# A change to a kernel

A Trainium2 kernel in raw Bass. Each change is traced through the code before it is run; then its result is given, and at the end why.

## The inputs

From the reference program:

~~~python
D_MODEL = 1024
BATCH = 1
SEQ = 1024
DEPTH = 2
DEC_BATCH = 8
DEC_SEQ = 1
PAST_LEN = 4096
PAGE_SIZE = 128
HEAD_DIM = 64
A_WIDTH = D_MODEL // 2
CONV_W = 3
B_HEADS = (D_MODEL // 2) // HEAD_DIM
B_KV_HEADS = 2
SWA_WINDOW = 128
C_WIDTH = D_MODEL // 2
POOL_WINDOWS = (2, 4, 8, 16)
POOL_GROUPS = len(POOL_WINDOWS)
POOL_GC = C_WIDTH // POOL_GROUPS
POOL_PAD = max(POOL_WINDOWS) - 1
D_HEADS = (D_MODEL // 2) // HEAD_DIM
DIL_PATTERNS = ((128, 1), (512, 4), (2048, 16))
DIL_MAX_WINDOW = max(w for w, _ in DIL_PATTERNS)
MEM_LEN = 256
CA_HEADS = 4
CA_HEAD_DIM = D_MODEL // CA_HEADS
FFN_HIDDEN = -(-8 * D_MODEL // (3 * 256)) * 256
N_EVEN = (DEPTH + 1) // 2
N_ODD = DEPTH // 2
EVEN_IN = 3 * A_WIDTH + (B_HEADS + 2 * B_KV_HEADS) * HEAD_DIM
EVEN_SPLITS = (A_WIDTH, 2 * A_WIDTH, 3 * A_WIDTH, 3 * A_WIDTH + B_HEADS * HEAD_DIM,
               3 * A_WIDTH + (B_HEADS + B_KV_HEADS) * HEAD_DIM)
EVEN_MIX = A_WIDTH + B_HEADS * HEAD_DIM
RMS_EPS = 1e-6
~~~

The reference program's inputs, by name, type and shape:

~~~text
x_prompt: float32 [1, 1024, 1024]
x_sample: float32 [8, 1, 1024]
mem_prompt: float32 [1, 256, 1024]
cache_conv: float32 [1, 8, 2, 512]
cache_swa_k: float32 [1, 8, 128, 2, 64]
cache_swa_v: float32 [1, 8, 128, 2, 64]
state_pool: float32 [1, 8, 15, 512]
cache_dil_k: float32 [1, 8, 2048, 8, 64]
cache_dil_v: float32 [1, 8, 2048, 8, 64]
cache_mem_k: float32 [2, 8, 256, 4, 256]
cache_mem_v: float32 [2, 8, 256, 4, 256]
norm_mix: float32 [2, 1024]
norm_ca: float32 [2, 1024]
norm_mem: float32 [2, 1024]
norm_ffn: float32 [2, 1024]
norm_final: float32 [1024]
w_in_even: float32 [1, 1024, 2304]
conv_w: float32 [1, 3, 512]
sinks: float32 [1, 8]
w_out_even: float32 [1, 1024, 1024]
w_in_odd: float32 [1, 1024, 2048]
pool_w: float32 [1, 4, 128, 128]
pool_scale: float32 [1, 512]
w_out_odd: float32 [1, 1024, 1024]
w_ca_q: float32 [2, 1024, 1024]
w_ca_kv: float32 [2, 1024, 2048]
w_ca_o: float32 [2, 1024, 1024]
w_ffn_in: float32 [2, 1024, 5632]
w_ffn_out: float32 [2, 2816, 1024]
~~~

## The kernel

This version passes the check below. Parts that the changes do not touch are left out, as marked.

~~~python
from contextlib import ExitStack
import numpy as np
import concourse.bass as bass
from concourse import mybir
F32 = mybir.dt.float32
F32R = mybir.dt.float32r
ALU = mybir.AluOpType
ACT = mybir.ActivationFunctionType
AX_X = mybir.AxisListType.X
P = 128
D = 1024
SEQ = 1024
BATCH_S = 8
TOK = SEQ + BATCH_S
CH = D // P
TILE = TOK // 3
# ... lines 17 to 20 left out
HALF = TOK // 2
PART = HALF // 2
# ... lines 23 to 71 left out
PRODUCTS = ("B11", "T2", "B21", "T3", "T1", "T4", "B22")
# ... lines 73 to 77 left out
LO_ORDER = [(kp, name) for kp in (0, 1) for name in PRODUCTS] + [
    (2, "T2"), (2, "B11"), (2, "B21"), (3, "B11"), (3, "B21"), (3, "T2"), (2, "T1"), (3, "T1"), (2, "T3"), (3, "T3"),
    (2, "B22"), (3, "B22"), (2, "T4"), (3, "T4")]
FIRST_ORDER = (0, 2, 1, 4, 3, 6, 5)
FIRST_BANKS = {0: (7, 0), 2: (1, 2), 1: (3, 4), 4: (5, 6), 3: (3, 4), 6: (7, 0), 5: (3, 4)}
# ... lines 83 to 89 stand in the diff
DOWN_BANKS = (((0, 1), (2, 7)), ((3, 4), (5, 6)))
DOWN_SPLITS = [(name, kp) for name in PRODUCTS for kp in (0, 1)]
HID_SLOT = {"B11": 0, "B12": 1, "B21": 2, "B22": 3}
T_SLOT = {"T1": 0, "T2": 1, "T3": 2, "T4": 3}
HID_STORES = 16 * (2 * (FFN_STEPS - 1) + 1)
AHEAD_SLOTS = {4: 2, 5: 1, 6: 1, 7: 2, 8: 1, 9: 1, 10: 2, 11: 1, 12: 1, 13: 2}
def down_banks(u, b):
    return DOWN_BANKS[(b % 2) ^ u]
def closing(k):
    return next(c for c in CLOSING if c >= k)
def tile_plan(name):
    three = lambda who: [(b, who) for b in range(3)]
# ... lines 102 to 132 left out
PER_TILE = {"squared": 1, "added": 1, "hi_ready": 1, "lo_ready": 1}
PER_NORM = {"zeroed": 1, "summed": 3, "rooted": 3, "rsqrted": 3}
MEM_NORM = {"mem_squared": 2, "mem_added": 3, "mem_summed": 1, "mem_rooted": 1, "mem_rsqrted": 1, "mem_hi": 2, "mem_lo": 2}
def phases():
    out = []
    tiles = lambda n, events=PER_TILE: {e: n * k for e, k in events.items()}
    out.append(("into_mix0", 1, 0, tiles(3 * CH) | {"added": 9}))
    for l in range(2):
# ... lines 141 to 157 left out
        out.append((f"norm_ca{l}", 1, 0, PER_NORM | MEM_NORM))
        out.append((f"crosspre{l}", 1, 1, {}))
        for h in range(CA_HEADS):
            out.append((f"cross{l}_{h}", 1, 6 if h < CA_HEADS - 1 else 5,
# ... lines 162 to 169 stand in the diff
                                "hi_split": 0, "hi_cast": 7 * pairs, "half_split": 0, "unit_started": 0}
        out.append((f"ffnpre{l}", 1, 2, paired(1) | gates | {"gate_ready": 4}))
        out.append((f"ffn{l}", FFN_STEPS - 1, 4, paired(2) | gates | {"hid_done": 3, "joined": 4}))
        out.append((f"ffnlast{l}", 1, 2, paired(1) | {"hid_done": 3}))
# ... lines 174 to 184 left out
            events |= {"tile_done": len(plan), "freed_dve": len(plan)}
# ... lines 186 to 189 left out
PHASES = phases()
# ... lines 191 to 193 left out
def at(event, phase, turn=0, k=0):
    base = CREDIT.get(event, 0)
    for name, turns, _, events in PHASES:
        per = events.get(event, 0)
        if name == phase:
            return turn * per + (base + k)
        base += turns * per
    raise KeyError(phase)
# ... lines 202 to 219 left out
    before = [j for j in range(p - 1, -1, -1) if plan[j][0] == bank]
# ... lines 221 to 228 left out
def pairs_ahead(phase, turn=0):
    units = {name: n for name, _, n, _ in PHASES}
    ahead = sum(turns * units for name, turns, units, _ in PHASES[:[p[0] for p in PHASES].index(phase)])
# ... lines 232 to 243 left out
def groups(kind, emptying=False):
# ... lines 245 to 255 left out
def pipeline(kind, emptying=False):
# ... lines 257 to 268 left out
def heads_view(buf, kind, job, rows=P):
# ... lines 270 to 273 left out
def slot_value(layer, crossing, turn, part=0):
    base, per = (0, 1) if layer == 0 else (8, 1) if crossing else (4, 2)
    return turn * (16 * per) + 16 * (base + part + 1)
def stored_before(layer, crossing, turn, part=0):
# ... lines 278 to 288 left out
def program(nc, dram):
    ctx = ExitStack()
    with ctx:
# ... lines 292 to 314 left out
        rs = place("rs", [P, TOK])
# ... lines 316 to 318 left out
        places = {}
        def over(*items, start=None):
            at_, out = start or region, []
            for name, shape, dt in items:
                places[name] = at_
                out.append(place(name, shape, dt, offset=at_))
                at_ += -(-int(np.prod(shape[1:])) * 4 // 32) * 32
            return out
# ... lines 327 to 355 left out
        g_hi, g_lo, mem_hi, mem_lo, ptc, qdc = over(
# ... lines 357 to 361 left out
        ones = over(("ones", [P, P], F32), start=places["qdc"])[0]
# ... lines 363 to 371 left out
        hid_hi, hid_lo, gate, c23, c2_early = over(
            ("hid_hi", [P, 2, TOK], F32R), ("hid_lo", [P, 2, TOK], F32R), ("gate", [P, 2, TOK], F32),
            ("c23", [P, 20, HALF], F32R), ("c2_early", [P, 8, HALF], F32R))
        c0, c1, w_sum, rs_ca = over_h(
# ... lines 376 to 384 left out
        y_split = [over((f"y{n}", [P, 2, 2, 7, HALF], F32R), start=places[at_])[0] for n, at_ in enumerate(("c0", "c23"))]
        y_val = [over((f"y{n}_val", [P, 2, 2, 7, HALF], F32), start=places[at_])[0] for n, at_ in enumerate(("c0", "c23"))]
        hid_last = over(("hid_last", [P, 2, TOK], F32), start=places["c23"])[0]
        hid_spill = nc.dram_tensor("hid_spill", (FFN_STEPS, P, 4, HALF), F32, kind="Internal").ap()
# ... lines 389 to 395 stand in the diff
            ("pool_hist", [P, 4, BATCH_S, POOL_PAD], F32), ("pool_w", [P, 4, P], F32), ("pool_rcp", [P, 4, 16], F32),
            ("pool_gain", [P, 4], F32), start=places["sq_all"] + 4 * CH * TOK)
        diagonal, root_cols, inv_cols = over(
            ("diagonal", [P, 3, TILE], F32), ("root_cols", [P, 3, 4], F32), ("inv_cols", [P, 3, 4], F32), start=places["gate"])
        def combination(kind, kp, name):
# ... lines 401 to 406 left out
            else:
                split_, value, key = c23, c23_val, (kp, name, part)
                n = 2 * FREED_FIRST.index(key) if key in FREED_FIRST else 2 * FREED_LAST.index(key) + 1
            return (value if kind in ("val", "above") else split_)[:, n, :]
        lin3 = ctx.enter_context(nc.psum_tensor("linear", [P, 4 * 512], F32))
        lin = [lin3[:, 512 * i:512 * i + 512] for i in range(3)]
        ps_s = ctx.enter_context(nc.psum_tensor("ps_scores", [P, 1024], F32))
        ps_t = ctx.enter_context(nc.psum_tensor("ps_turned", [P, 1024], F32))
        ps_o = lin3[:, 1536:2048]
        score_banks = {"mem": [(ps_s[:, :], ps_s[:, 512:1024]), (lin3[:, 0:1024], lin3[:, 512:1024])]}
        score_banks["swa"] = [(ps_s[:, 0:512], ps_s[:, 512:1024]), (ps_t[:, 512:1024], lin3[:, 1024:1536])]
        sq_banks = [ps_t[:, 512:1024], ps_o[:, :]]
# ... lines 419 to 425 stand in the diff
        sem = {n: ctx.enter_context(nc.semaphore(n)) for n in names}
        gate_sem = {n: ctx.enter_context(nc.semaphore(f"passed_{n}")) for n in ("pe", "act", "dve", "pool")}
        dve_step = ctx.enter_context(nc.semaphore("dve_step"))
        landed = [ctx.enter_context(nc.semaphore(f"unit_landed{i}")) for i in range(2)]
        loads = {n: ctx.enter_context(nc.semaphore(f"load_{n}")) for n in
                 ("x00", "x01", "x1", "x2", "gains", "consts", "att0", "pool1", "att1", "mem0", "mem1", "k_slot", "v_slot", "mask1")}
        consts_set = ctx.enter_context(nc.semaphore("consts_set"))
# ... lines 433 to 438 stand in the diff
        INTO = {}
        for l in range(2):
            INTO |= {f"out{l}": (GAINS.index(f"ca{l}"), g_hi, g_lo), f"caout{l}": (GAINS.index(f"ffn{l}"), None, None),
                     f"into_mix{l}": (GAINS.index(f"mix{l}"), h_hi, h_lo)}
        TILE_COLUMNS = [(t, j, o, min(P, b - o), 2 * t + j if j < 2 else 6 + t)
                        for t, (a, b) in enumerate(TILES) for j, o in enumerate(range(a, b, P))]
        @block.sync
        def _(sp):
            sp.dma_start(gains[:], dram["gains"]).then_inc(loads["gains"], 16)
            def unit_in(n, s, buf):
                sp.dma_start(buf, dram["w"][bass.ds(n, 1)].rearrange("a p n -> p (a n)")).then_inc(landed[s], 16)
            def pairs_in(start, end):
                with sp.Fori(0, end - start) as i:
                    for s in range(2):
                        sp.wait_ge(sem["unit_split"], 2 * i + (2 * start + s + 1))
                        unit_in(2 * i + (2 * start + s), s, w_raw[:, s, :])
            def pair_in(i, first, buf):
                sp.wait_ge(sem["unit_split"], 2 * i + (2 * first + 1))
                unit_in(2 * i + 2 * first, 0, w_raw[:, 0, :])
                unit_in(2 * i + (2 * first + 1), 1, buf)
            done = 0
            for l in range(2):
# ... lines 461 to 467 stand in the diff
                pair_in(0, end - 1, w_more[:, :])
                done = end
            pairs_in(done, N_UNITS // 2)
            for t, (a, b) in enumerate(TILES):
                for half in range(2):
                    sp.wait_ge(sem["answered"], at("answered", "norm_final", 0, 2 * t + half + 1))
                    c = slice(4 * half, 4 * half + 4)
                    sp.dma_start(dram["y"][:, c, a:b], answer[:, c, a:b]).then_inc(stored["y"], 16)
            sp.wait_ge(stored["past"], 32)
        @block.gpsimd
        def _(pool):
# ... lines 479 to 484 left out
            def high(out, src):
                pool.tensor_scalar(out, src, 1.0, 0.0, ALU.mult, ALU.add).then_inc(sem["hi_split"], 1)
            def low(out, src, hi, event):
                return pool.tensor_tensor(out, src, hi.bitcast(F32), ALU.subtract).then_inc(sem[event], 1)
            def plain(ahead, started, his, product=None):
                for s in range(2):
                    pool.wait_ge(landed[s], 16 * ahead + 16)
# ... lines 492 to 508 left out
            def pair(l, ph, i, m, second=w_raw[:, 1, :]):
# ... lines 510 to 515 left out
                def summed(n):
# ... lines 517 to 570 left out
                        pool.wait_ge(sem["added"], at("added", "into_final", 0, (CH - 1) * t + n - 1))
                    pool.sem_inc(gate_sem["pool"], 1)
                    pool.tensor_tensor(rs[:, a:b], sq_all[:, 0, a:b] if n == 1 else rs[:, a:b], sq_all[:, n, a:b], ALU.add
                                       ).then_inc(sem["added"], 1)
        @block.tensor
        def _(pe):
            def past_waits():
                pe.sem_inc(gate_sem["pe"], 1)
            def sums(t, value, banks=sum_banks):
                a, b = TILES[t]
                pe.wait_ge(sem["added"], value)
                pe.matmul(banks[t][:, 0:b - a], ones[:], rs[:, a:b], start=True, stop=True).then_inc(sem["summed"], 1)
# ... lines 583 to 586 left out
                pe.wait_ge(sem["freed_dve"], at("freed_dve", phase))
# ... lines 588 to 602 left out
                mm.then_inc(sem["tile_done"], 1)
# ... lines 604 to 610 left out
                        pe.wait_ge(sem["freed_dve"], bank_wait(phase, 0, t)[1])
# ... lines 612 to 772 left out
            def ca_out(l):
                ph, source = f"caout{l}", f"casplit{l}"
# ... lines 775 to 812 left out
                    pe.wait_ge(sem["freed_dve"], at("freed_dve", ph, 0, 7))
# ... lines 814 to 818 left out
                    pe.wait_ge(sem["freed_dve"], at("freed_dve", ph, 0, 9))
# ... lines 820 to 838 left out
                            pe.wait_ge(sem["freed_dve"], bank_wait(ph, 0, 9)[1])
# ... lines 840 to 848 left out
                            mm.then_inc(sem["tile_done"], 1)
# ... lines 850 to 863 left out
            def ffn(l):
                def first_pair(ph, source):
                    norm = f"norm_ffn{l}"
                    def bank_free(b, t):
                        done = at("freed_dve", ph)
                        if b == 0:
                            pe.wait_ge(sem["freed_dve"], done - 2)
                        elif b == 2:
                            pe.wait_ge(sem["freed_dve"], done - 1 + t)
                        elif b == 4:
                            pe.wait_ge(sem["added"], at("added", source, 3, 4))
                        elif b in (3, 6, 5):
                            pe.wait_ge(sem["freed_dve"], done + 2 * FIRST_READS.index({3: 1, 6: 0, 5: 3}[b]) + t + 1)
                    for b, part in FIRST_STEPS:
                        name = PRODUCTS[b]
                        if part == 0:
                            pe.wait_ge(sem["block_split"], at("block_split", ph, 0, FIRST_ORDER.index(b) + 1))
# ... lines 881 to 888 stand in the diff
                                tokens = slice(PART * t, PART * t + PART)
                                hi, lo = combination("hi", kp, name)[:, tokens], combination("lo", kp, name)[:, tokens]
                                place_ = FIRST_SLOT[b]
                                c = slice(512 * (place_ % 2) + P * kp, 512 * (place_ % 2) + P * kp + P)
                                for j, (w, a) in enumerate(((w_hi, hi), (w_hi, lo), (w_lo, hi))):
                                    mm = pe.matmul(lin[FIRST_BANKS[b][t]][:, 0:PART], w[:, place_ // 2, c], a,
                                                   start=(b in FIRST_OPENING and kp == 0 and j == 0),
                                                   stop=(kp == CH // 2 - 1 and j == 2), skip_group_check=True)
                                    if t == 0 and kp == 0 and j == 0:
# ... lines 898 to 918 stand in the diff
                        if j == 0:
                            pe.wait_ge(sem["diagonal"], at("diagonal", f"norm_ffn{l}", 0, t + 1))
                        c = slice(P * j, P * j + m)
                        mm = pe.matmul(ffn_spread_banks[t][:, c], ones[0:m, :], diagonal_ffn[0:m, t, c], start=True, stop=True)
                        if j == 2:
                            mm.then_inc(sem["spread_out"], 1)
                def pair(ph, i, m, p):
                    for b, name in enumerate(PRODUCTS):
                        pe.wait_ge(sem["block_split"], at("block_split", ph, i, 7 * m + b + 1))
                        for t in range(2):
# ... lines 929 to 932 left out
                                pe.wait_ge(sem["freed_dve"], at("freed_dve", ph, i, back[bank]))
                            else:
                                pe.wait_ge(sem["freed_dve"], bank_wait(ph, i, p)[1])
# ... lines 936 to 945 left out
                            mm.then_inc(sem["tile_done"], 1)
# ... lines 947 to 954 left out
                            pe.wait_ge(sem["freed_dve"], at("freed_dve", ph, g, before))
# ... lines 956 to 969 left out
                            mm.then_inc(sem["tile_done"], 1)
# ... lines 971 to 973 left out
                        pe.wait_ge(sem["freed_dve"], at("freed_dve", ph, 0, (-3, -3, -2)[p]))
                    else:
                        pe.wait_ge(sem["freed_dve"], bank_wait(ph, 0, p)[1])
# ... lines 977 to 994 left out
                    pe.wait_ge(sem["added"], at("added", "into_final", 0, (CH - 1) * (t + 1)))
# ... lines 996 to 999 left out
                    mm.then_inc(sem["summed"], 1)
                def spread_inverse(t):
                    pe.wait_ge(sem["diagonal"], at("diagonal", "norm_final", 0, t + 1))
# ... lines 1003 to 1005 left out
                    mm.then_inc(sem["spread_out"], 1)
                first_pair(f"ffnpre{l}", f"caout{l}")
                pe.wait_ge(sem["rsqrted"], at("rsqrted", f"norm_ffn{l}", 0, 3))
# ... lines 1009 to 1050 left out
                        pe.wait_ge(sem["freed_dve"], at("freed_dve", "att0", i, 3))
# ... lines 1052 to 1098 left out
                        pe.wait_ge(sem["freed_dve"], at("freed_dve", ph, 0, 3 if i == PAIRS - 1 else 5 if k == 0 else 6))
# ... lines 1100 to 1171 left out
            for i in range(PAIRS):
# ... lines 1173 to 1177 left out
                def key(position):
# ... lines 1179 to 1212 left out
                if i + 1 in Q_AHEAD:
                    ahead = f"att1_{i + 1}"
# ... lines 1215 to 1227 left out
        def _(act):
            def past_waits():
                act.sem_inc(gate_sem["act"], 1)
            def copy(out, in_, **kw):
                return act.activation(out, in_, ACT.Copy, **kw)
            def root(name, t, banks=sum_banks):
                a, b = TILES[t]
                act.wait_ge(sem["summed"], at("summed", name, 0, t + 1))
                act.activation(rs[:, a:b], banks[t][:, 0:b - a], ACT.Sqrt, bias=eps[:, 0:1], scale=1.0 / D
                               ).then_inc(sem["rooted"], 1)
# ... lines 1238 to 1245 left out
                    act.wait_ge(sem["added"], at("added", source, turn, k - 1))
# ... lines 1247 to 1253 left out
                    act.wait_ge(sem["freed_dve"], at("freed_dve", phase, i, p + 1))
# ... lines 1255 to 1261 left out
                act.wait_ge(sem["freed_dve"], at("freed_dve", phase))
                act.wait_ge(sem["tile_done"], at("tile_done", phase))
# ... lines 1264 to 1349 left out
            def cross(l):
# ... lines 1351 to 1358 left out
                for h in range(CA_HEADS):
                    ph = f"cross{l}_{h}"
                    act.wait_ge(sem["tile_done"], at("tile_done", ph, 0, 1))
# ... lines 1362 to 1364 left out
                    act.wait_ge(sem["freed_dve"], at("freed_dve", ph, 0, 4))
                    act.dma_start(dram["mem_k"][l, h].rearrange("p c n -> p (c n)"), kc[:, :, :].rearrange("p c n -> p (c n)")).then_inc(stored["k"], 16)
                    def values_turned():
                        act.wait_ge(sem["freed_dve"], at("freed_dve", ph, 0, 9))
# ... lines 1369 to 1371 left out
                        copy(vnatc[:, :, :], ps_t[:, 512:1024].rearrange("p (m d) -> p m d", m=2)).then_inc(sem["v_ready"], 1)
# ... lines 1373 to 1375 left out
                    def sooner(n):
                        if h == CA_HEADS - 1:
                            past_waits()
                            high_piece(mixc, g_hi, *SOONER[n])
                    if h == CA_HEADS - 1:
                        act.wait_ge(sem["tile_done"], at("tile_done", ph, 0, 7))
                        for n in range(4):
                            sooner(n)
                    attention(ph, 0, "mem", mixc, 2 * h, p_c, ptc, psc, drawnc[h], values=(kv_slotc[:, :], dram["mem_cache_v"][l, h]),
                              ahead={("T", 0): values_turned, ("V", 1): lambda: sooner(4), ("V", 2): lambda: sooner(5),
# ... lines 1386 to 1388 left out
                def high(kp, *names):
                    for name in names:
                        copy(combination("hi", kp, name), combination("val", kp, name)).then_inc(sem["combo_hi"], 1)
                def made(n):
                    act.wait_ge(sem["t_made"], at("t_made", f"norm_ffn{l}", 0, n))
                def square(i, p):
                    act.wait_ge(sem["freed_dve"], at("freed_dve", f"caout{l}", i, p + 1))
                    u, t = (p % 2, p // 2) if i == 3 else (p // 3, p % 3)
                    follow(f"caout{l}", i, p, slice(2 * i + u, 2 * i + u + 1), *TILES[t], banks=ca_sq_banks,
                           sq=sq_last[:, p - 4, :] if i == 3 and p > 3 else None)
# ... lines 1399 to 1404 stand in the diff
                made(26)
                high(2, "B11")
# ... lines 1407 to 1410 left out
                first_cast(l, 0)
                first_cast(l, 2)
                square(3, 4)
# ... lines 1414 to 1420 stand in the diff
                copy(combination("hi", 3, "T1"), hid_val[:, 1, 0:HALF]).then_inc(sem["combo_hi"], 1)
                first_cast(l, 3)
                high(2, "T3")
                made(35)
                high(3, "T3")
                first_cast(l, 6)
# ... lines 1427 to 1436 stand in the diff
                mm.then_inc(sem["rooted"], 1)
            def first_roots(l, ahead):
                ph = f"norm_ffn{l}"
                act.wait_ge(sem["col_inverted"], at("col_inverted", ph, 0, 1))
                for t, j, o, m, n in TILE_COLUMNS:
# ... lines 1442 to 1455 stand in the diff
                    act.wait_ge(landed[0], 16 * pairs_ahead(ph) + 16)
                    act.wait_ge(sem["unit_started"], at("unit_started", ph))
                else:
                    act.wait_ge(sem["w_summed"], at("w_summed", ph, 0, {1: 2, 4: 2, 3: 3, 5: 3, 6: 4}[b]))
                    act.wait_ge(sem["product_started"], at("product_started", ph, 0, {1: 1, 4: 1, 3: 3, 5: 3, 6: 5}[b]))
                past_waits()
                copy(w_hi[:, place_ // 2, 512 * (place_ % 2):512 * (place_ % 2) + 512], block_of[b]).then_inc(sem["hi_cast"], 1)
            def ffn(l):
                quarters = [(0, slice(0, HALF)), (1, slice(HALF, TOK)), (1, slice(0, HALF)), (0, slice(HALF, TOK))]
                def gates(ph, i, p, first, ahead, order=quarters):
                    for n, (c, half) in enumerate(order):
# ... lines 1467 to 1469 left out
                            act.wait_ge(sem["freed_dve"], at("freed_dve", ph, i, p + 6))
                        else:
                            act.wait_ge(sem["gate_ready"], at("gate_ready", ph, i, n + (first or 0)))
                        act.activation(gate[:, c, half], gate[:, c, half], ACT.Silu).then_inc(sem["gated"], 1)
                def store(ph, i, step, event, buf, to, n):
                    act.wait_ge(sem[event], at(event, ph, i, n))
                    past_waits()
                    act.dma_start(to[bass.ds(step, 1)].rearrange("a p s n -> p (a s n)"), buf).then_inc(stored["hid"], 16)
                def hid_high(n):
                    c, half = quarters[n]
                    copy(hid_hi[:, c, half], hid_last[:, c, half]).then_inc(sem["hid_hi"], 1)
# ... lines 1481 to 1587 left out
                act.wait_ge(sem["tile_done"], at("tile_done", ph))
                def added(t, n):
                    act.wait_ge(sem["freed_dve"], at("freed_dve", ph, 0, CH * t + n + 1))
# ... lines 1591 to 1611 left out
                    act.wait_ge(sem["summed"], at("summed", "norm_final", 0, t + 1))
# ... lines 1613 to 1616 left out
                    mm.then_inc(sem["rooted"], 1)
                def diagonals(t):
                    act.wait_ge(sem["rsqrted"], at("rsqrted", "norm_final", 0, t + 1))
# ... lines 1620 to 1623 left out
                    mm.then_inc(sem["diagonal"], 1)
# ... lines 1625 to 1672 left out
            act.wait_ge(sem["freed_dve"], at("freed_dve", "kv0", 0, 6))
# ... lines 1674 to 1678 left out
                    act.wait_ge(sem["freed_dve"], at("freed_dve", "att0", i, 9))
# ... lines 1680 to 1686 left out
                        act.wait_ge(sem["tile_done"], at("tile_done", "att0", PAIRS - 1, 10 + t))
                        act.wait_ge(sem["freed_dve"], at("freed_dve", "att0", PAIRS - 1, 10 + t))
# ... lines 1689 to 1698 left out
                act.wait_ge(sem["freed_dve"], at("freed_dve", f"split{l}"))
# ... lines 1700 to 1730 left out
                act.wait_ge(sem["freed_dve"], at("freed_dve", "pool1", 0, 3 * g + 3))
# ... lines 1732 to 1767 left out
                        act.wait_ge(sem["tile_done"], at("tile_done", ph, 0, 6))
# ... lines 1769 to 1773 left out
                            act.wait_ge(sem["freed_dve"], at("freed_dve", ph, 0, 9))
# ... lines 1775 to 1807 left out
            act.wait_ge(sem["freed_dve"], at("freed_dve", "att1pre", 0, 3))
# ... lines 1809 to 1819 left out
                act.wait_ge(sem["freed_dve"], at("freed_dve", ph, 0, 6))
# ... lines 1821 to 1841 left out
        def _(dve):
            steps = [0]
            def past_waits():
                dve.sem_inc(gate_sem["dve"], 1)
            def zero(name, value=0.0):
                dve.memset(ones[:], 1.0)
                dve.memset(rs[:], value).then_inc(sem["zeroed"], 1)
                dve.wait_ge(sem["zeroed"], at("zeroed", name, 0, 1))
# ... lines 1850 to 1852 left out
                    dve.wait_ge(sem["added"], at("added", source, turn, o - chain + 1))
# ... lines 1854 to 1856 left out
                                  ).then_inc(sem["added"], 1)
# ... lines 1858 to 1865 left out
                dve.wait_ge(sem["rooted"], at("rooted", name, 0, t + 1))
                dve.reciprocal(rs[:, a:b], rs[:, a:b]).then_inc(sem["rsqrted"], 1)
                dve.wait_ge(sem["rsqrted"], at("rsqrted", name, 0, t + 1))
# ... lines 1869 to 1878 left out
                dve.wait_ge(sem["tile_done"], at("tile_done", phase, turn, p + 1))
                dve.tensor_tensor(out, lin[tile_plan(phase)[p][0]][:, 0:w], factor, ALU.mult).then_inc(sem["freed_dve"], 1)
# ... lines 1881 to 2011 left out
            def combine(l):
                ph, source = f"norm_ffn{l}", f"caout{l}"
# ... lines 2014 to 2027 left out
                def low(kp, name, src=None):
                    assert LO_ORDER[lows[0]] == (kp, name)
                    lows[0] += 1
                    dve.wait_ge(sem["combo_hi"], at("combo_hi", ph, 0, lows[0]))
                    dve.tensor_tensor(combination("lo", kp, name), combination("val", kp, name) if src is None else src,
                                      combination("hi", kp, name).bitcast(F32), ALU.subtract).then_inc(sem["combo_lo"], 1)
# ... lines 2034 to 2121 left out
                dve.wait_ge(sem["freed_dve"], at("freed_dve", source, 3, 5))
# ... lines 2123 to 2126 left out
                dve.wait_ge(sem["tile_done"], at("tile_done", source, 3, 6))
# ... lines 2128 to 2130 left out
                dve.tensor_tensor(difference, b12, combination("val", 3, "B11"), ALU.subtract).then_inc(sem["t_made"], 1)
# ... lines 2132 to 2134 left out
                dve.wait_ge(sem["freed_dve"], at("freed_dve", source, 3, 6))
# ... lines 2136 to 2139 left out
                dve.tensor_tensor(combination("val", 3, "T2"), combination("val", 3, "B22"), difference, ALU.subtract
                                  ).then_inc(sem["t_made"], 1)
# ... lines 2142 to 2145 left out
                dve.tensor_tensor(combination("val", 3, "T3"), combination("val", 3, "B22"), b12, ALU.subtract
                                  ).then_inc(sem["t_made"], 1)
                low(3, "T2")
                low(2, "T1")
# ... lines 2150 to 2156 stand in the diff
                value(2, "B22", "B22")
# ... lines 2158 to 2187 stand in the diff
                regate(f"ffnpre{l}", 0, 1, FIRST_QUARTERS)
                first_read(l, 5)
                scaled(3, 3, 5)
                assert count[0] == MADE and lows[0] == len(LO_ORDER)
            FIRST, SECOND = slice(0, HALF), slice(HALF, TOK)
            QUARTERS = [(0, FIRST), (1, SECOND), (1, FIRST), (0, SECOND)]
            FIRST_QUARTERS = [QUARTERS[n] for n in (0, 1, 3, 2)]
            def read(ph, i, p, b, saved, out, factor, op):
                for t in range(2):
# ... lines 2197 to 2200 left out
                    dve.wait_ge(sem["tile_done"], at("tile_done", ph, i, q + 1))
# ... lines 2202 to 2229 left out
            def first_read(l, b):
                ph = f"ffnpre{l}"
                s1, s6, s67 = gate[:, 1, FIRST], gate[:, 0, SECOND], gate[:, 1, SECOND]
                out, one, made_by = {0: (s1, None, None), 1: (s6, s1, 0), 2: (gate[:, 0, FIRST], s1, 0), 3: (s67, s1, 0),
                                     4: (s67, s67, 3), 6: (s6, s6, None), 5: (s1, s1, 0)}[b]
                for t in range(2):
                    tokens = slice(PART * t, PART * t + PART)
                    bank = lin[FIRST_BANKS[b][t]][:, 0:PART]
                    def read_before(product):
                        dve.wait_ge(sem["freed_dve"], at("freed_dve", ph, 0, 2 * FIRST_READS.index(product) + t + 1))
                    dve.wait_ge(sem["tile_done"], at("tile_done", ph, 0, 2 * FIRST_ORDER.index(b) + t + 1))
                    if b == 4:
                        read_before(1)
                        dve.tensor_tensor(s6[:, tokens], bank, s6[:, tokens], ALU.add).then_inc(sem["doubled"], 1)
                    if made_by is not None:
                        read_before(made_by)
                    if b == 6:
                        dve.wait_ge(sem["doubled"], at("doubled", f"norm_ffn{l}", 0, t + 1))
                    if one is None:
                        op = dve.tensor_copy(out[:, tokens], bank)
                    else:
                        op = dve.tensor_tensor(out[:, tokens], bank, one[:, tokens], ALU.add)
                    op.then_inc(sem["freed_dve"], 1)
# ... lines 2253 to 2274 left out
            def ffn(l):
                b11, b12, b21, b22 = (hid_out[:, c, half] for c in range(2) for half in (FIRST, SECOND))
                made = lambda name: hid_joined[:, T_SLOT[name], :]
                def late_regate(ph, i, b):
                    c, half = QUARTERS[b + 2]
                    dve.wait_ge(sem["gated"], at("gated", ph, i))
                    dve.tensor_tensor(gate[:, c, half], gate[:, c, half], rs[:, half], ALU.mult).then_inc(sem["regated"], 1)
                with dve.Fori(0, FFN_STEPS - 1) as i:
# ... lines 2283 to 2288 left out
                    past_waits()
# ... lines 2290 to 2304 left out
                def low(g, k):
                    name, kp = DOWN_SPLITS[k]
                    n = PRODUCTS.index(name)
                    dve.wait_ge(sem["y_hi"], at("y_hi", down_ph, g, k + 1))
                    dve.tensor_tensor(y_split[g % 2][:, kp, 1, n, :], y_val[g % 2][:, kp, 1, n, :],
                                      y_split[g % 2][:, kp, 0, n, :].bitcast(F32), ALU.subtract).then_inc(sem["y_lo"], 1)
                for b in range(7):
                    up_read(f"ffnlast{l}", 0, b, HID_STORES + HID_STORES * l)
                    if b < 2:
                        late_regate(f"ffnlast{l}", 0, b)
                    if 3 <= b < 6:
                        low(0, 2 * b - 6)
                        low(0, 2 * b - 5)
                added = {}
                def halves(ap):
                    return ap.rearrange("p (t n) -> p t n", t=2)
                def x_part(u, m, which):
                    return x[:, 2 * (2 * u + m) + int(which[0]) - 1, (FIRST, SECOND)[int(which[1]) - 1]]
# ... lines 2323 to 2328 left out
                def down_read(g, u, b, m):
                    dve.wait_ge(sem["tile_done"], at("tile_done", down_ph, g, 14 * u + 2 * b + m + 1))
# ... lines 2331 to 2333 left out
                    if (u, m, which) in added:
                        dve.wait_ge(sem["acc_added"], at("acc_added", f"ffnend{l}", 0, added[u, m, which]))
# ... lines 2336 to 2343 left out
                for g in range(GROUPS):
                    done = 0
                    for s in range(14):
                        u, b = divmod(s, 7)
                        for m in range(2):
                            down_read(g, u, b, m)
                        if g == 0 and s < 4:
                            low(0, 6 + 2 * s)
                            low(0, 7 + 2 * s)
                        if g < GROUPS - 1:
                            for _ in range(AHEAD_SLOTS.get(s, 0) if g == 0 else 1):
                                low(g + 1, done)
                                done += 1
                            continue
                        if 4 <= s < 8:
                            hid_low(f"ffnend{l}", s - 4)
                        for m in range(2):
                            if b == 2:
                                add_acc(u, m, "12", 1)
                            if b == 3:
                                add_acc(u, m, "21", None)
                            if b == 5:
                                add_acc(u, m, "22", 4)
                ph = f"ffnend{l}"
                dve.wait_ge(sem["acc_added"], at("acc_added", ph, 0, 12))
                def add_chunk(k):
                    xs = x[:, k % CH, slice(*TILES[k // CH])]
                    dve.wait_ge(sem["tile_done"], at("tile_done", ph, 0, k + 1))
                    dve.tensor_tensor(xs, lin[tile_plan(ph)[k][0]][:, 0:TILE], xs, ALU.add).then_inc(sem["freed_dve"], 1)
                dve.memset(ones[:], 1.0).then_inc(sem["zeroed"], 1)
                if l == 0:
                    def low(k):
                        low_part("into_mix1", 0, k, slice(k % CH, k % CH + 1), *TILES[k // CH])
# ... lines 2377 to 2829 left out
~~~

## The check

Each version is built for the chip and then run in the instruction-level simulator with its race detector on. The run must end, and the outputs must be finite and agree with the reference within bounds. A version can fail by a data race, a semaphore race, a deadlock, NaN or inf, wrong values, a read of memory that it has not written, or a refusal by the build. The simulator fills memory that was never written with NaN and refuses most reads of bytes that still belong to an earlier tile. The race detector takes semaphore waits and drains, with what follows from them, as order. Queue order serves between TensorE's matmuls and transposes, except in the row-tile case below; on another engine it does not order a compute instruction's write after an earlier compute instruction's read, whatever the distance. It also counts as data races, when nothing orders them, two engines on one PSUM bank and 32-partition quadrant, reads included; two matmuls from different row tiles of one tiling mode into one bank and quadrant; and two Pool instructions in which different Q7 cores both read or both write the same 16 partitions, the cores being counted from each operand's start partition. A wait on an engine's compute instruction covers its earlier compute instructions. Most reads of SBUF or PSUM bytes last written under another tensor's name are refused, padding included.

## Change 1, to the kernel above

~~~diff
--- before.py
+++ after.py
@@ -83,7 +83,7 @@
 FIRST_SLOT = {0: 0, 2: 1, 1: 2, 4: 3, 3: 0, 5: 1, 6: 2}
 FIRST_OPENING = (0, 2, 1, 4, 6)
 FIRST_STEPS = [(0, 0), (2, 0), (0, 1), (2, 1), (1, 0), (4, 0), (1, 1), (4, 1), (3, 0), (3, 1), (6, 0), (6, 1), (5, 0), (5, 1)]
-FIRST_READS = (0, 1, 2, 3, 4, 6, 5)
+FIRST_READS = (0, 1, 3, 2, 4, 6, 5)
 FIRST_CASTS = (0, 2, 1, 4, 3, 6, 5)
 MADE = 36
 GROUPS = (FFN_STEPS - 1) // 2
@@ -162,8 +162,8 @@
                         job_events(len(JOBS["mem"]) + 1) | {"q_spread": 1, "v_turned": 1, "v_ready": 1}))
         out.append((f"casplit{l}", 1, 0, {"hi_ready": 12, "lo_ready": 12}))
         out.append((f"caout{l}", 4, 2, {"squared": 6, "added": 6}))
-        out.append((f"norm_ffn{l}", 1, 0, {"zeroed": 1, "summed": 1, "rooted": 1, "root_scaled": 2, "rsqrted": 3, "col_inverted": 1,
-                                           "diagonal": 3, "spread_out": 3, "rs_squared": 1, "rs_kept": 1, "doubled": 2, "t_made": MADE, "combo_hi": len(LO_ORDER),
+        out.append((f"norm_ffn{l}", 1, 0, {"zeroed": 1, "summed": 1, "rooted": 1, "rsqrted": 3, "col_inverted": 1, "col_scaled": 1,
+                                           "diagonal": 3, "spread_out": 3, "rs_kept": 1, "doubled": 2, "t_made": MADE, "combo_hi": len(LO_ORDER),
                                                       "combo_lo": len(LO_ORDER)}))
         gates = {"gate_ready": 3, "gated": 4, "regated": 4}
         paired = lambda pairs: {"product_started": 7 * pairs, "block_split": 7 * pairs, "w_summed": 4 * pairs,
@@ -389,7 +389,8 @@
         t_spill = nc.dram_tensor("t_spill", (FFN_STEPS - 1, P, 4, HALF), F32, kind="Internal").ap()
         sq_last = over(("sq_last", [P, 2, TILE], F32), start=places["hid_hi"])[0]
         diagonal_ffn = over(("diagonal_ffn", [P, 3, TILE], F32), start=places["hid_hi"])[0]
-        rs_ca2 = over(("rs_ca2", [P, TOK], F32), start=places["hid_hi"] + 4 * TOK)[0]
+        col_ca = over(("col_ca", [P, 9], F32), start=places["ptc"] + 512)[0]
+        root_row = nc.dram_tensor("root_row", (1, TOK), F32, kind="Internal").ap()
         col_roots, col_inv = over(("col_roots", [P, 9], F32), ("col_inv", [P, 9], F32), start=places["hid_hi"] + 4 * TOK)
         sq_all = over(("sq_all", [P, CH, TOK], F32), start=places["c23"])[0]
         pool_hist, pool_w, pool_rcp, pool_gain = over(
@@ -419,7 +420,7 @@
         ca_sq_banks = [ps_t[:, 0:512], ps_t[:, 512:1024]]
         sum_banks = [ps_s[:, 0:512], ps_s[:, 512:1024], ps_t[:, 0:512]]
         ffn_spread_banks = [lin[1], lin[2], ps_t[:, 0:512]]
-        ffn_columns = ps_o[:, :]
+        ffn_columns = ps_t[:, 512 + 320:1024]
         lin += [ps_s[:, 0:512], ps_s[:, 512:1024], ps_t[:, 0:512], ps_t[:, 512:1024], ps_o[:, :]]
         bank_pair = {(0, 1): lin3[:, 0:1024], (2, 7): lin3[:, 1024:2048], (3, 4): ps_s[:, :], (5, 6): ps_t[:, :]}
         names = sorted({e for _, _, _, ev in PHASES for e in ev})
@@ -433,6 +434,8 @@
         stored = {n: ctx.enter_context(nc.semaphore(f"stored_{n}")) for n in ("k", "v", "u", "y", "past", "hid")}
         y_landed = [[ctx.enter_context(nc.semaphore(f"landed_y{n}_{name}")) for name in PRODUCTS] for n in range(2)]
         hid_landed = ctx.enter_context(nc.semaphore("landed_hid"))
+        roots_out = ctx.enter_context(nc.semaphore("roots_out"))
+        roots_in = ctx.enter_context(nc.semaphore("roots_in"))
         block = ctx.enter_context(nc.Block())
         def flat(ap):
             return ap if len(ap.shape) == 2 else ap.rearrange("p a n -> p (a n)")
@@ -461,7 +464,6 @@
                 start, end = pairs_ahead(f"ffn{l}"), pairs_ahead(f"ffnend{l}")
                 pairs_in(done, start)
                 sp.wait_ge(sem["t_made"], at("t_made", f"norm_ffn{l}", 0, MADE))
-                sp.wait_ge(sem["rs_squared"], at("rs_squared", f"norm_ffn{l}", 0, 1))
                 with sp.Fori(0, (end - start) // 2) as i:
                     pair_in(2 * i, start, w_more[:, :])
                     pair_in(2 * i, start + 1, w_raw[:, 1, :])
@@ -881,8 +883,6 @@
                         for t in range(2):
                             if part == 0:
                                 bank_free(b, t)
-                            if (b, part, t) == (6, 0, 0):
-                                pe.wait_ge(sem["rooted"], at("rooted", norm, 0, 1))
                             for kp in (2 * part, 2 * part + 1):
                                 if t == 0:
                                     pe.wait_ge(sem["combo_lo"], at("combo_lo", norm, 0, LO_ORDER.index((kp, name)) + 1))
@@ -898,21 +898,16 @@
                                         mm.then_inc(sem["product_started"], 1)
                             if part == 1:
                                 mm.then_inc(sem["tile_done"], 1)
-                        if (b, part) == (3, 1):
+                        if (b, part) == (6, 0):
                             column_roots()
-                        if (b, part) == (6, 1):
-                            spread_roots((0, 1))
-                        if (b, part) == (5, 0):
-                            spread_roots((2,))
+                    spread_roots((0, 1, 2))
                 def column_roots():
-                    pe.wait_ge(sem["root_scaled"], at("root_scaled", f"norm_ffn{l}", 0, 2))
-                    pe.wait_ge(sem["freed_dve"], at("freed_dve", f"ffnpre{l}", 0, 2 * FIRST_READS.index(0) + 1))
+                    pe.wait_ge(sem["added"], at("added", f"caout{l}", 3, 6))
                     for t, j, o, m, n in TILE_COLUMNS:
-                        mm = pe.matmul(ffn_columns[0:m, n:n + 1], rs[:, o:o + m], ones[:, 0:1], start=True, stop=True)
+                        mm = pe.matmul(ffn_columns[0:m, n:n + P], rs[:, o:o + m], ones[:], start=True, stop=True, skip_group_check=True)
                     mm.then_inc(sem["summed"], 1)
                 def spread_roots(tiles):
-                    read_ = FIRST_READS.index(4 if 2 in tiles else 2)
-                    pe.wait_ge(sem["freed_dve"], at("freed_dve", f"ffnpre{l}", 0, 2 * read_ + 2))
+                    pe.wait_ge(sem["freed_dve"], at("freed_dve", f"ffnpre{l}", 0, 2 * FIRST_READS.index(4) + 2))
                     for t, j, o, m, n in TILE_COLUMNS:
                         if t not in tiles:
                             continue
@@ -1399,6 +1394,15 @@
                 for i in range(4):
                     for p in range(4 if i == 3 else 6):
                         square(i, p)
+                        if (i, p) == (0, 2):
+                            act.wait_ge(sem["rs_kept"], at("rs_kept", f"norm_ffn{l}", 0, 1))
+                            act.dma_start(root_row[:, :], rs_ca[0:1, :]).then_inc(roots_out, 16)
+                        if (i, p) == (1, 2):
+                            act.wait_ge(roots_out, 16 * l + 16)
+                            for j in range(3):
+                                m = min(P, TILE - P * j)
+                                act.dma_start(col_ca[0:m, (j if j < 2 else 6):(6 if j < 2 else 9):(2 if j < 2 else 1)],
+                                              root_row.rearrange("a (t n) -> n (a t)", t=3)[P * j:P * j + m, :]).then_inc(roots_in, 16)
                         if i and p == 1:
                             made(8 * i)
                             high(i - 1, *(("T2",) if i == 3 else PRODUCTS))
@@ -1414,7 +1418,7 @@
                 first_cast(l, 1)
                 first_cast(l, 4)
                 square(3, 5)
-                act.activation(rs_ca2[:], rs_ca[:], ACT.Square).then_inc(sem["rs_squared"], 1)
+                first_copy(l)
                 made(33)
                 high(3, "T2")
                 high(2, "T1")
@@ -1427,10 +1431,10 @@
                 made(36)
                 high(2, "B22")
                 high(3, "B22")
+                first_cast(l, 5)
                 high(2, "T4")
                 high(3, "T4")
                 act.activation(inv[:, 0:1], eps[:, 0:1], ACT.Sqrt)
-                first_cast(l, 5)
                 act.wait_ge(sem["summed"], at("summed", f"norm_ffn{l}", 0, 1))
                 for m, c in ((P, slice(0, 6)), (TILE - 2 * P, slice(6, 9))):
                     mm = act.activation(col_roots[0:m, c], ffn_columns[0:m, c], ACT.Sqrt, scale=1.0 / D)
@@ -1442,14 +1446,20 @@
                     mm = copy(diagonal_ffn[0:m, t, P * j:P * j + m], ident[0:m, 0:m], scale=col_inv[0:m, n:n + 1])
                     if j == 2:
                         mm.then_inc(sem["diagonal"], 1)
+                ahead()
                 act.activation(inv[:, 1:2], eps[:, 0:1], ACT.Silu)
                 for t, (a, b) in enumerate(TILES):
-                    if t == 2:
-                        ahead()
                     act.wait_ge(sem["spread_out"], at("spread_out", ph, 0, t + 1))
                     copy(rs[:, a:b], ffn_spread_banks[t][:, 0:TILE]).then_inc(sem["rsqrted"], 1)
             a11, a12, a21, a22 = (w_raw[:, s, 512 * k:512 * k + 512] for s in range(2) for k in range(2))
             block_of = (a11, w_sum[:, 1, :], a12, a21, w_sum[:, 0, :], a22, w_sum[:, 1, :])
+            def first_copy(l):
+                ph = f"ffnpre{l}"
+                for t in range(2):
+                    act.wait_ge(sem["freed_dve"], at("freed_dve", ph))
+                    act.wait_ge(sem["tile_done"], at("tile_done", ph, 0, t + 1))
+                    past_waits()
+                    copy(gate[:, 1, PART * t:PART * t + PART], lin[FIRST_BANKS[0][t]][:, 0:PART]).then_inc(sem["freed_dve"], 1)
             def first_cast(l, b):
                 ph, place_ = f"ffnpre{l}", FIRST_SLOT[b]
                 if b in (0, 2):
@@ -2150,7 +2160,6 @@
                 low(3, "T1", difference)
                 last_weight_sum()
                 weight_low(3)
-                first_read(l, 0)
                 first_read(l, 1)
                 low(2, "T3")
                 low(3, "T3")
@@ -2158,30 +2167,31 @@
                 weight_low(6)
                 square(3, 4)
                 square(3, 5)
-                dve.wait_ge(sem["added"], at("added", source, 3, 6))
-                dve.wait_ge(sem["rs_squared"], at("rs_squared", ph, 0, 1))
-                for half in (FIRST, SECOND):
-                    dve.tensor_tensor(rs[:, half], rs[:, half], rs_ca2[:, half], ALU.mult).then_inc(sem["root_scaled"], 1)
                 low(2, "B22")
                 low(3, "B22")
                 weight_low(5)
+                first_read(l, 3)
+                low(2, "T4")
+                low(3, "T4")
                 first_read(l, 2)
-                first_read(l, 3)
+                dve.wait_ge(roots_in, 48 * l + 48)
                 dve.wait_ge(sem["rooted"], at("rooted", ph, 0, 1))
                 past_waits()
+                for m, c in ((P, slice(0, 6)), (TILE - 2 * P, slice(6, 9))):
+                    op = dve.tensor_tensor(col_roots[0:m, c], col_roots[0:m, c], col_ca[0:m, c], ALU.mult)
+                op.then_inc(sem["col_scaled"], 1)
+                dve.wait_ge(sem["col_scaled"], at("col_scaled", ph, 0, 1))
                 for m, c in ((P, slice(0, 6)), (TILE - 2 * P, slice(6, 9))):
                     op = dve.reciprocal(col_inv[0:m, c], col_roots[0:m, c])
                 op.then_inc(sem["col_inverted"], 1)
                 first_read(l, 4)
-                low(2, "T4")
-                low(3, "T4")
+                first_read(l, 6)
                 def scaled(n, roots_, product):
                     c, half = FIRST_QUARTERS[n]
                     dve.wait_ge(sem["rsqrted"], at("rsqrted", ph, 0, roots_))
                     dve.wait_ge(sem["freed_dve"], at("freed_dve", f"ffnpre{l}", 0, 2 * FIRST_READS.index(product) + 2))
                     dve.tensor_tensor(gate[:, c, half], gate[:, c, half], rs[:, half], ALU.mult).then_inc(sem["gate_ready"], 1)
                 scaled(0, 2, 2)
-                first_read(l, 6)
                 scaled(1, 3, 4)
                 scaled(2, 3, 6)
                 regate(f"ffnpre{l}", 0, 0, FIRST_QUARTERS)
~~~

### Trace

1. Hunks in order.
- `FIRST_READS` becomes (0,1,3,2,4,6,5), which changes the values waited on in `freed_dve`.
- Events: `root_scaled` and `rs_squared` go, and `col_scaled` comes.
- `rs_ca2` goes. `col_ca` [P,9] arrives at `ptc`+512, with a DRAM tensor `root_row` (1,1032).
- `ffn_columns` moves from `ps_o` to `ps_t[:, 832:1024]` (bank 6, 192 columns).
- Two semaphores, `roots_out` and `roots_in`.
- SP drops its `rs_squared` wait.
- PE drops the `rooted` wait at (6,0,0). `column_roots` moves after (6,0) and writes P columns per matmul. All spreads move to the end.
- ACT gains four DMAs per layer, gains `first_copy`, casts block 5 earlier and calls `ahead()` earlier.
- DVE loses `first_read(l, 0)` and the row scaling, gains a column scaling, and has its reads reordered.

2. `freed_dve` now has two producers: ACT increments it twice in `first_copy`, DVE afterwards. Can DVE's wait for ACT's second copy be met by DVE's own increment? In `first_read(l, 1)`, t=0 waits for base+1 and increments, and t=1 waits for base+2. Taken alone, ACT's first and DVE's first would meet base+2. However, DVE ran `low(3, "T2")` earlier, which waits `combo_hi` = 20 ((3,"T2") is entry 20 of `LO_ORDER`). ACT issues `high(3, "T2")` after `first_copy(l)`, and a wait on an engine's compute instruction covers its earlier compute instructions. Both copies are therefore done before DVE reads, so this closes.

3. Can ACT's wait in `first_copy` hang? It needs `tile_done` 1 and 2, product 0 (B11). PE runs (0,0), (2,0), (0,1), needing B11 of kp 0 to 3 and B21 of kp 0 and 1. `LO_ORDER` puts these at entries up to 18, before (3,"T2"). Casts 0 and 2 precede `first_copy` on ACT. Some of the `high` calls are in omitted lines, but order in `LO_ORDER` places them before `made(33)`. No cycle shows.

4. Bank frees with the new order: product 3 waits for read 1 (index 1, values 3 and 4), and product 6 waits for read 0 (values 1 and 2, the ACT copies). Product 5 waits for read 3 (index 2, values 5 and 6), and banks 3 and 4 are last read by product 3 then. `first_read(l, 4)` needs reads 1 and 3, both earlier. `first_read(l, 3)` comes before `low(2, "T4")`, and nothing product 3 needs is T4. `weight_low(5)` needs ACT's cast of block 5, now ahead of `high(2, "T4")`, so DVE's and ACT's orders agree.

5. Column DMAs: `root_row` is written from `rs_ca[0:1, :]` after `rs_kept`, then read after `roots_out` ≥ 16l+16. That is the full 16, as the Trainium skill's DMA page requires. Destinations: j=0 gives columns 0,2,4, j=1 gives 1,3,5, and j=2 gives 6,7,8 on 88 rows (344−256). They match n = 2t+j and 6+t. Three DMAs make 48, and DVE waits 48l+48, the full sum. At layer 1 the DRAM write follows `rs_kept` of layer 1, after DVE's wait of layer 0. `col_ca` is read on just the rows written. The extent of `ptc` and the users of those bytes are in omitted lines.

6. Bank 6: product 4's second half occupies columns 0:258 there and is unread when `column_roots` runs. The new matmuls begin at column 320, so n ≤ 8 ends at 320+136 = 456 < 512. `start=True` clears bits but not data, per the Trainium skill's PSUM page, and product 4 has ended at (4,1). DVE reads bank 6 in `first_read(l, 4)` only after `rooted`, which follows ACT's reads and `summed`. Squares through that bank are covered by the `added` (3,6) wait. No bank conflict follows.

7. Contents of the columns. The line is `pe.matmul(ffn_columns[0:m, n:n + P], rs[:, o:o + m], ones[:], start=True, ...)`. Each product is m rows by 128 identical columns, written at n..n+127. Are all nine columns still right at the end? `TILE_COLUMNS` runs t outside and j inside, so n goes 0, 1, 6, 2, 3, 7, 4, 5, 8.
- n=0 writes 0..127; n=1 writes 1..128; n=6 writes 6..133 on 88 rows.
- n=2 (t=1, 128 rows) writes 2..129 and overwrites column 6. n=3 does so again.
- n=7 writes 7..134 on 88 rows.
- n=4 (t=2) writes 4..131, overwriting 6 and 7. n=5 writes 5..132, overwriting both again on all 128 rows.
- n=8 writes 8..135 and leaves 6 and 7 alone.
With ascending n the scheme would keep every column; this order does not. Every matmul has `start=True`, so each overwrites, and matmuls land in issue order.

8. Final state: columns 0 to 5 and 8 are right. Columns 6 and 7 hold the n=5 sums, tokens 816..943, on rows 0..87. ACT takes `ffn_columns[0:m, 6:9]` into `col_roots`. DVE multiplies by `col_ca`, which belongs to the right tokens, and inverts. `diagonal_ffn` for t=0, j=2 and t=1, j=2 uses these. So `rs` is wrong for tokens 256..343 and 600..687, taken from the square sums of tokens 816..903. All of this is finite and written, so no NaN or refused read arises. `rs` scales `gate` in `scaled` and the regates, so 176 tokens get a wrong FFN contribution in each layer. Even for statistically similar tokens, 1024 squares scatter by some percent, far outside what a hi/lo split kernel aims at.

9. Remaining places. `col_roots` sits at `hid_hi`+4·TOK = 4128 bytes, just past `diagonal_ffn` (3·344·4 = 4128). The T1 value in `hid_val[:, 1, ...]` is consumed before `square(3, 5)` on DVE, hence before `added` and `summed`. The column scaling has its own wait, `col_scaled`. Spreads use banks 1, 2 and 5 after read 4, so reads 2 and 4 are done. The body of `ahead` is left out; whether it waits on `gate_ready` cannot be told from the printed lines.

10. The overwrite of columns 6 and 7 is certain on every schedule and silent. The synchronisation followed above closes; `ptc` and `ahead` stay unseen. The forecast is a run that ends with finite outputs that miss the reference.

Verdict before the run: it gives wrong values (chance of passing: 6 in 100).

### Result

The version was refused by the build.

~~~text
ValueError: Your last dimension for col_ca_158 ap.ap=[[9, 128], [2, 3]] isn't contiguous! This results in O(n) DMAs for 1 element each. Fix or silence with `dma_start(..., allow_slow_non_contiguous=True)` or `with nc.allow_non_contiguous_dma(reason=...)`, which add [1, 1] padding
  line 2823, in kernel: program(nc, dram)
  line 1222, in program: @block.scalar
  line 1730, in _: cross(0)
  line 1404, in cross: act.dma_start(col_ca[0:m, (j if j < 2 else 6):(6 if j < 2 else 9):(2 if j < 2 else 1)],
~~~

## Trying a fix

The message names the destination of change 1's first column DMA, j = 0: `col_ca[0:m, 0:6:2]` is `[[9, 128], [2, 3]]`, three columns two apart, so the last dimension has step 2. Its source has the same slip: `"a (t n) -> n (a t)"` ends in step 344, so j = 2, whose destination is contiguous, would likely be refused too. Without the allow flag, the repair needs unit last steps on both sides: one DMA per column of `TILE_COLUMNS`, with `root_row` declared as a column. Both patterns then end in `[1, 1]`; the allow flag stays unused. Nine DMAs raise the full count from 48 to 144 per layer. The refusal hid step 7's fault: in `column_roots`, n = 6 and 7 are overwritten by later, lower n. Ascending n keeps every column.

~~~diff
--- before.py
+++ after.py
@@ -391,5 +391,5 @@
         diagonal_ffn = over(("diagonal_ffn", [P, 3, TILE], F32), start=places["hid_hi"])[0]
         col_ca = over(("col_ca", [P, 9], F32), start=places["ptc"] + 512)[0]
-        root_row = nc.dram_tensor("root_row", (1, TOK), F32, kind="Internal").ap()
+        root_row = nc.dram_tensor("root_row", (TOK, 1), F32, kind="Internal").ap()
         col_roots, col_inv = over(("col_roots", [P, 9], F32), ("col_inv", [P, 9], F32), start=places["hid_hi"] + 4 * TOK)
         sq_all = over(("sq_all", [P, CH, TOK], F32), start=places["c23"])[0]
@@ -904,5 +904,5 @@
                 def column_roots():
                     pe.wait_ge(sem["added"], at("added", f"caout{l}", 3, 6))
-                    for t, j, o, m, n in TILE_COLUMNS:
+                    for t, j, o, m, n in sorted(TILE_COLUMNS, key=lambda column: column[4]):
                         mm = pe.matmul(ffn_columns[0:m, n:n + P], rs[:, o:o + m], ones[:], start=True, stop=True, skip_group_check=True)
                     mm.then_inc(sem["summed"], 1)
@@ -1397,11 +1397,9 @@
                         if (i, p) == (0, 2):
                             act.wait_ge(sem["rs_kept"], at("rs_kept", f"norm_ffn{l}", 0, 1))
-                            act.dma_start(root_row[:, :], rs_ca[0:1, :]).then_inc(roots_out, 16)
+                            act.dma_start(root_row.rearrange("n a -> a n"), rs_ca[0:1, :]).then_inc(roots_out, 16)
                         if (i, p) == (1, 2):
                             act.wait_ge(roots_out, 16 * l + 16)
-                            for j in range(3):
-                                m = min(P, TILE - P * j)
-                                act.dma_start(col_ca[0:m, (j if j < 2 else 6):(6 if j < 2 else 9):(2 if j < 2 else 1)],
-                                              root_row.rearrange("a (t n) -> n (a t)", t=3)[P * j:P * j + m, :]).then_inc(roots_in, 16)
+                            for t, j, o, m, n in TILE_COLUMNS:
+                                act.dma_start(col_ca[0:m, n:n + 1], root_row[o:o + m, :]).then_inc(roots_in, 16)
                         if i and p == 1:
                             made(8 * i)
@@ -2175,5 +2173,5 @@
                 low(3, "T4")
                 first_read(l, 2)
-                dve.wait_ge(roots_in, 48 * l + 48)
+                dve.wait_ge(roots_in, 144 * l + 144)
                 dve.wait_ge(sem["rooted"], at("rooted", ph, 0, 1))
                 past_waits()
~~~

Every column DMA now ends in a unit step on both sides, and nine completions of 16 give the 144 that DVE awaits per layer. Ascending n makes each column's last writer its own matmul, with n = 8 still carrying `summed`. The risk left lies in unprinted lines: who uses the bytes at `ptc` + 512, and what the earlier `ahead()` waits for. A hidden race or deadlock there is possible, but a pass is likelier. Chance of passing: 70 in 100.

The patched version passed the check.

The run confirms that the patched version builds and passes the simulator check; it was not run on a chip. No flag is used, and the stepped last dimension that the message names is gone. The patch gives up three loads for nine in each layer, and the values still travel one element per row, so the single-element transfers that the message warns of remain. The new DMAs did not run alone.

## Why change 1 failed

The rule is the builder's, and the message states it: in a raw Bass kernel like this one, a DMA's stepped last dimension must be made contiguous unless explicitly allowed. The Trainium skill's DMA page only advises this. Before the change `col_ca` and its loads did not exist; `rs_ca2` scaled whole rows.

The second fault's rule is that overlapping `start=True` matmuls leave the last writer's data. Before, each matmul wrote one column, `n:n + 1`, so any order was safe.

On a chip. The build refuses this version, so no program exists and nothing reaches a chip.

The trace in hindsight. Step 5 missed the refusal. Its column numbers and totals hold, but it worked out that "j=0 gives columns 0,2,4" and closed on semaphore totals and column numbering, assuming that such a destination was a legal DMA operand. The slice has step 2 and the source view steps 344 elements, so the builder's view of both should have been asked about. Knowledge of the builder's rule was needed for the answer.

Steps 7 and 8 describe a second fault, which recounts correctly from the code. It was not run, since the build stops first. The patched version does not have it: `sorted(TILE_COLUMNS, key=lambda column: column[4])` makes the column number ascend. The size of the error in step 8 was an estimate.

Step 10's forecast of a run that ends was false, because it rested on step 5's assumption that the version builds. The two places that it left unseen, `ptc` and `ahead`, raised no objection in the patched version's run.

To carry over. When a change adds a DMA with a stepped slice or a rearranged view, write out the last dimension's step for both operands: if it is not 1, look for the explicit allowance before counting semaphores.
